# A change to a kernel

A Trainium2 kernel in Tile. Each change is traced through the code before it is run; then its result is given, and at the end why.

## The inputs

From the reference program:

~~~python
D_MODEL = 1024
BATCH = 1
SEQ = 256
DEPTH = 2
GRID_W = 64
CTX_LEN = 256
N_MIXERS = 2
N_MLA_LAYERS = (DEPTH + 1) // 2
N_GDN_LAYERS = DEPTH // 2
DEEPNORM_ALPHA = (2.0 * DEPTH) ** 0.25
DEEPNORM_BETA = (8.0 * DEPTH) ** -0.25
N_MOD = 6
LN_EPS = 1e-5
RMS_EPS = 1e-6
MLA_HEADS = D_MODEL // 128
MLA_Q_RANK = D_MODEL // 2
MLA_KV_RANK = D_MODEL // 4
MLA_NOPE = 128
MLA_ROPE = 64
MLA_V = 128
MLA_IN_W = MLA_Q_RANK + MLA_KV_RANK + MLA_ROPE
MLA_SCALE = (MLA_NOPE + MLA_ROPE) ** -0.5
Q_BLOCK = 128
ROPE_THETA = 10000.0
GDN_K_HEADS = D_MODEL // 128
GDN_V_HEADS = 2 * GDN_K_HEADS
GDN_DK = 128
GDN_DV = 128
GDN_KW = GDN_K_HEADS * GDN_DK
GDN_VW = GDN_V_HEADS * GDN_DV
GDN_QKV_W = 2 * GDN_KW + GDN_VW
GDN_IN_W = GDN_QKV_W + GDN_VW + 4 * GDN_V_HEADS
GDN_CONV = 5
CHUNK = 64
D_FF = int(math.ceil(8 * D_MODEL / 3 / 256)) * 256
kernel_name = 'hybrid_mla_gdn_dit_prefix_trunk'
_drawn_inputs = setup_inputs
def setup_inputs(seed: int = 0) -> dict:
    key = jax.random.key(seed)
    ks = jax.random.split(key, 24)
    f32 = jnp.float32
    def nrm(i, shape, std=1.0):
        return std * jax.random.normal(ks[i], shape, f32)
    D = D_MODEL
    nA, nB = N_MLA_LAYERS, N_GDN_LAYERS
    a_log = jnp.log(jax.random.uniform(ks[20], (nB, 2, GDN_V_HEADS), f32, 1.0, 16.0))
    dt = jnp.exp(jax.random.uniform(ks[21], (nB, 2, GDN_V_HEADS), f32, math.log(1e-3), math.log(1e-1)))
    dt_bias = dt + jnp.log(-jnp.expm1(-dt))
    return {
        'x': nrm(0, (BATCH, SEQ, D)),
        'c': nrm(1, (BATCH, D)),
        'ctx': nrm(2, (BATCH, CTX_LEN, D)),
        'c_ctx': nrm(3, (D,)),
        'w_mod': nrm(4, (DEPTH, D, N_MOD * D), D ** -0.5),
        'b_mod': nrm(5, (DEPTH, N_MOD * D), 0.01),
        'ln1_g': 1.0 + nrm(6, (DEPTH, D), 0.02),
        'ln1_b': nrm(7, (DEPTH, D), 0.01),
        'ln2_g': 1.0 + nrm(8, (DEPTH, D), 0.02),
        'ln2_b': nrm(9, (DEPTH, D), 0.01),
        'w_ffn_in': nrm(10, (DEPTH, D, 2 * D_FF), D ** -0.5),
        'w_ffn_out': nrm(11, (DEPTH, D_FF, D), DEEPNORM_BETA * D_FF ** -0.5),
        'mla_w_in': nrm(12, (nA, D, MLA_IN_W), D ** -0.5),
        'mla_q_norm': 1.0 + nrm(13, (nA, MLA_Q_RANK), 0.02),
        'mla_kv_norm': 1.0 + nrm(14, (nA, MLA_KV_RANK), 0.02),
        'mla_w_q_up': nrm(15, (nA, MLA_Q_RANK, MLA_HEADS * (MLA_NOPE + MLA_ROPE)), MLA_Q_RANK ** -0.5),
        'mla_w_kv_up': nrm(16, (nA, MLA_KV_RANK, MLA_HEADS * (MLA_NOPE + MLA_V)), MLA_KV_RANK ** -0.5),
        'mla_w_out': nrm(17, (nA, MLA_HEADS * MLA_V, D), DEEPNORM_BETA * (MLA_HEADS * MLA_V) ** -0.5),
        'gdn_w_in': nrm(18, (nB, D, GDN_IN_W), D ** -0.5),
        'gdn_conv': nrm(19, (nB, GDN_CONV, GDN_QKV_W), GDN_CONV ** -0.5),
        'gdn_a_log': a_log,
        'gdn_dt_bias': dt_bias,
        'gdn_norm': 1.0 + nrm(22, (nB, GDN_DV), 0.02),
        'gdn_w_out': nrm(23, (nB, GDN_VW, D), DEEPNORM_BETA * GDN_VW ** -0.5),
    }
def setup_inputs(seed=0):
    import zlib
    import numpy as np
    out = dict(_drawn_inputs(seed))
    spreads = {}
    factors = {'b_mod': 6.295,
     'ln1_b': 4.061,
     'ln2_b': 3.783,
     'mla_q_norm': 8.0,
     'mla_kv_norm': 8.0,
     'gdn_norm': 8.0}
    for name, (base, spread) in spreads.items():
        noise = np.random.default_rng([zlib.crc32(name.encode()), seed]).standard_normal(out[name].shape)
        drawn = base * np.exp(spread * noise) if base else spread * noise
        out[name] = jnp.asarray(drawn.astype(out[name].dtype))
    for name, factor in factors.items():
        out[name] = (out[name] * factor).astype(out[name].dtype)
    return out
~~~

## The kernel

This version passes the check below. Parts that the changes do not touch are left out, as marked.

~~~python
from collections import deque
from contextlib import ExitStack, nullcontext
import concourse.bass as bass
import concourse.tile as tile
from concourse import mybir
from concourse._compat import with_exitstack
F32 = mybir.dt.float32
F32R = mybir.dt.float32r
I32 = mybir.dt.int32
AF = mybir.ActivationFunctionType
ALU = mybir.AluOpType
AX = mybir.AxisListType.X
PSUM = bass.MemoryType.PSUM
P = 128
D = 1024
NB = D // P
TS = 256
T = 2 * TS
# ... lines 19 to 22 left out
RMS_EPS = 1e-6
# ... lines 24 to 32 left out
PC_BMOD = _take(96)
# ... lines 34 to 40 left out
NPAR = _off
# ... lines 42 to 50 left out
GC_CEN = _take(2 * P)
GC_AFT = _take(2 * P)
GC_MASK = _take(2 * P)
GC_CMASK = _take(64)
# ... lines 55 to 72 stand in the diff
def tile_trunk(ctx: ExitStack, tc: tile.TileContext, xT, params, consts, gconsts, wmod, w0, w1, out):
    nc = tc.nc
    V, S, G, PE = nc.vector, nc.scalar, nc.gpsimd, nc.tensor
    cp = ctx.enter_context(tc.tile_pool(name="cp", bufs=1))
    bp = ctx.enter_context(tc.tile_pool(name="bp", bufs=1))
    dr = ctx.enter_context(tc.tile_pool(name="dr", bufs=1, space=bass.MemoryType.DRAM))
    env = {}
    def open_pool(st, name, bufs=1, **kw):
        return st.enter_context(tc.tile_pool(name=name, bufs=bufs, reuse_waits="tile", **kw))
    def open_psum(st, name, **tags):
        env["ps"] = open_pool(st, name, space=PSUM)
        env["tags"] = tags
    def bank(name="bank", tag="bank"):
        tags = env["tags"]
        if tag not in tags:
            tag = "bank" if "bank" in tags else "pj"
        return env["ps"].tile([P, 512], F32, name=name, tag=tag, bufs=tags[tag])
    def after(ins):
        return nullcontext() if ins is None else tc.issue_after(ins.ins)
    par = cp.tile([P, NPAR], F32, name="par")
# ... lines 93 to 101 stand in the diff
            self.ready, self.raw, self.cur, self.pos = deque(), None, None, 4
        def fetch(self):
            i, half = divmod(self.next, 2)
            self.next += 1
            wp = env["wp"]
            if half == 0:
                self.raw = wp.tile([P, 1024], F32, name="raw", tag="raw", bufs=env["raw"])
                nc.sync.dma_start(out=self.raw, in_=self.dram[i])
            src = self.raw[:, 512 * half:512 * half + 512]
            hi = wp.tile([P, 512], F32R, name="whi", tag="whi")
            lo = wp.tile([P, 512], F32R, name="wlo", tag="wlo")
            E = G if i % env["pool_lo"] == 1 else V
            with tc.high_priority(SPLIT_FIRST):
# ... lines 115 to 123 stand in the diff
        def take(self, n=1):
            if self.pos >= 4:
                self.prefetch()
                self.cur, self.pos = self.ready.popleft(), 0
# ... lines 128 to 130 left out
    def mm3(ps_ap, a, b, first, last, **kw):
        PE.matmul(ps_ap, a[0], b[0], start=first, stop=False, **kw)
        PE.matmul(ps_ap, a[0], b[1], start=False, stop=False, **kw)
        return PE.matmul(ps_ap, a[1], b[0], start=False, stop=last, **kw)
# ... lines 135 to 143 stand in the diff
        n = len(rhs)
        for k, r in enumerate(rhs):
            for p in ps_aps:
                mm3(p, st.take(), r, k == 0, k == n - 1)
    def rsqrt8(src, f, eps, n, pool):
        t = pool.tile([P, n], F32, name="rs_t", tag=f"rs_t{n}", bufs=1)
        y = pool.tile([P, n], F32, name="rs_y", tag=f"rs_y{n}", bufs=2)
        a = src
        if f is not None:
            a = pool.tile([P, n], F32, name="rs_a", tag=f"rs_a{n}", bufs=1)
            V.tensor_scalar(a, src, f, eps, op0=ALU.mult, op1=ALU.add)
        V.tensor_scalar(y.bitcast(I32), a.bitcast(I32), -0.5, MAGIC, op0=ALU.mult, op1=ALU.add)
# ... lines 156 to 163 stand in the diff
        for i, sq in enumerate(sqs):
            for t in range(n // P):
                with after(first):
# ... lines 167 to 173 stand in the diff
            sl = slice(t * P, t * P + P)
            V.tensor_scalar(dg[:, sl], ident, y[:, t:t + 1], -float(D) / 8, op0=ALU.mult, op1=ALU.mult)
            PE.matmul(bc[:, sl], o_mean, dg[:, sl], start=True, stop=True)
        return bc[:, 0:n]
    sc = cp.tile([P, 16], F32, name="sc")
    cst = cp.tile([P, NB, 32], F32, name="cst")
# ... lines 180 to 183 left out
    S.activation(sc, craw, AF.Tanh, scale=0.5)
    V.scalar_tensor_tensor(sc, sc, 1.0, craw, op0=ALU.add, op1=ALU.mult)
    V.tensor_scalar(cst[:, :, 0:2], sc.rearrange("p (k s) -> p k s", s=2), 0.5, None, op0=ALU.mult)
    modv = [cp.tile([P, 48, 2], F32, name=f"modv{l}") for l in range(2)]
    env["mods"] = deque()
    def mod_part(l, js, i):
        pool, tag, bufs, tag2, bufs2, ptag = env["mraw"]
        e, half = divmod(i, 2)
        w = pool.tile([P, 1024], F32, name="mraw", tag=tag, bufs=bufs)
        nc.sync.dma_start(out=w, in_=wmod[l, js[e], half])
        if i == 0:
            env["mps"] = bank("modps", ptag)
        p = env["mps"]
        for b in range(4):
            PE.matmul(p[32 * b:32 * b + 32, e * TS:e * TS + TS], cst[:, 4 * half + b], w[:, b * TS:b * TS + TS],
                      start=half == 0, stop=half == 1, tile_position=(0, 32 * b))
        if i < 3:
            return
        m = pool.tile([P, 2 * TS], F32, name="modsb", tag=tag2, bufs=bufs2)
        S.activation(m, p, AF.Copy)
        for t in range(4):
            PE.matmul(p[:, 2 * t:2 * t + 2], m[:, t * P:t * P + P], fold, start=True, stop=True)
        for e, j in enumerate(js):
            o = PC_BMOD + l * 48 + 2 * j
            V.tensor_tensor(modv[l][:, 2 * j:2 * j + 2], p[:, 4 * e:4 * e + 4].rearrange("p (m s) -> p m s", m=2),
                            par[:, o:o + 2].unsqueeze(2).to_broadcast([P, 2, 2]), op=ALU.add)
# ... lines 210 to 222 stand in the diff
        o = PC_LN + l * 32 + i * 8
        return par[:, o:o + 8]
    def tok(s):
        return slice(s * TS, s * TS + TS)
# ... lines 227 to 230 left out
    def ln_mod(l, g, b, lm, c_shift, c_scale):
        s1 = cp.tile([P, 8, 2], F32, name="ln1s", tag="ln1s")
        A = cp.tile([P, 8, 2], F32, name="lnA", tag="lnA")
        B = cp.tile([P, 8, 2], F32, name="lnB", tag="lnB")
        V.tensor_scalar(s1, mod(lm, c_scale), 1.0, None, op0=ALU.add)
        V.tensor_tensor(A, s1, lnp(l, g).unsqueeze(2).to_broadcast([P, 8, 2]), op=ALU.mult)
        V.tensor_tensor(B, s1, lnp(l, b).unsqueeze(2).to_broadcast([P, 8, 2]), op=ALU.mult)
        V.tensor_tensor(B, B, mod(lm, c_shift), op=ALU.add)
        return A, B
    class Residual:
        def __init__(self, r, n, pool, base, quick=False):
# ... lines 242 to 245 left out
            sq = self.pool.tile([P, self.n], F32, name="lnsq", tag="lnsq", bufs=2)
            S.activation(sq, self.r[:, m], AF.Square)
            return sq
        def count(self, j, x, last):
            nt = self.n // P
            if self.st is None:
                self.st = bank("lnstat", env["lntags"][0])
            for t in range(nt):
                with after(self.first):
                    ins = PE.matmul(self.st[:, j * nt + t:j * nt + t + 1], x[:, t * P:t * P + P], o_mean[:, 0:1],
                                    start=self.first is None, stop=last, skip_group_check=True)
                self.first = self.first or ins
        def add(self, p, g, m, streams, first, final):
            r = self.r
            base = self.base if first else r
            for i, s in enumerate(streams):
                V.scalar_tensor_tensor(r[:, m, tok(i)], p[:, tok(i)], g[:, m, s:s + 1], base[:, m, tok(i)], op0=ALU.mult, op1=ALU.add)
            if not final:
                return
            if m == 0:
                mp = bank("lnshift", env["lntags"][1])
                PE.matmul(mp[:, :self.n], o_mean, r[:, 0], start=True, stop=True)
                S.activation(self.shift, mp[:, :self.n], AF.Copy, scale=float(NB))
                V.tensor_tensor(r[:, 0], r[:, 0], self.shift, op=ALU.subtract)
                V.tensor_tensor(base[:, 1:NB], base[:, 1:NB], self.shift.unsqueeze(1).to_broadcast([P, NB - 1, self.n]), op=ALU.subtract)
            if m == 1:
                self.E.tensor_tensor(self.sum, r[:, 0], r[:, 1], op=ALU.add)
                V.tensor_tensor(self.sqs, self.square(0), self.square(1), op=ALU.add)
            elif 1 < m < NB - 1:
# ... lines 275 to 321 stand in the diff
        return [(u[0][:, k, sl], u[1][:, k, sl]) for k in range(n)]
    def mla(st, banks, pool, hp):
        ckv = (pool.tile([P, 2, T], F32R, name="ckvh"), pool.tile([P, 2, T], F32R, name="ckvl"))
        cq2 = hp.tile([P, 8, T], F32R, name="cq", tag="r")
# ... lines 326 to 332 left out
            return pool.tile([P, 2, T], F32, name="A", tag="A", bufs=10)
# ... lines 334 to 342 left out
            def squares():
                for m in range(n):
                    sq = pool.tile([P, T], F32, name="lrsq", tag="lrsq", bufs=2)
                    S.activation(sq, raws[m // 2][:, m % 2], AF.Square)
                    yield sq
# ... lines 348 to 419 left out
                        mx = pool.tile([P, 1], F32, name="mx", tag="mx", bufs=4)
# ... lines 421 to 446 left out
    def swiglu(st, up, n, res, g, streams, pool, nparts):
        k = NFF // nparts
        for q in range(nparts):
# ... lines 450 to 463 left out
                V.tensor_tensor(sg, sg, pu, op=ALU.mult)
                split(sg, hid[0][:, f], hid[1][:, f])
            hp_ = parts(hid, k, slice(0, n))
            for m in range(NB):
# ... lines 468 to 474 stand in the diff
        upl = parts(u, NB, tok(1))
        def tl(shape, tag, bufs=1, dt=F32):
            return pool.tile(list(shape), dt, name=tag, tag=tag, bufs=bufs)
        mask = tl([P, 2, P], "mask")
# ... lines 479 to 489 left out
        XA = [tl([P, 8, 64], f"XA{i}") for i in range(2)]
        def big():
            return tl([P, 1024], "N", NBUF)
        b1, b2, b3 = big(), big(), big()
# ... lines 494 to 501 left out
        tp = bank("batp", "tp")
# ... lines 503 to 513 left out
        V.tensor_scalar(flat(beta), flat(beta), 1.0, None, op0=ALU.add)
        V.reciprocal(flat(beta), flat(beta))
        S.activation(e, yv, AF.Abs)
        S.activation(e, e, AF.Exp, scale=-1.0)
        V.tensor_scalar(s_, e, 2.0, None, op0=ALU.add)
        V.reciprocal(s_, s_)
        V.tensor_tensor(s_, s_, e, op=ALU.mult)
        V.tensor_tensor(s2, s_, s_, op=ALU.mult)
# ... lines 522 to 524 left out
        V.scalar_tensor_tensor(q_, q_, 1.0, s_, op0=ALU.add, op1=ALU.mult)
        V.tensor_scalar(q_, q_, 2.0, None, op0=ALU.mult)
        V.scalar_tensor_tensor(q_, yv, 0.0, q_, op0=ALU.max, op1=ALU.add)
# ... lines 528 to 545 left out
        tp = bank("gccT", "av")
# ... lines 547 to 552 left out
        def proj_bank(name):
            early[0] += 1
            return bank(name, ("pj", "ch", "pj", "ch", "ch")[early[0] % 5] if early[2] else "pj")
# ... lines 556 to 558 left out
        def conv(p, fb, ns, dst):
            n = ns * TS
            def v3(t):
                return t[:, 0:n].rearrange("p (s t) -> p s t", s=ns)
            pad = pads[npad[0] % 4][:, 0:ns]
            npad[0] += 1
            S.activation(pad[:, :, 2:2 + TS], p.rearrange("p (s t) -> p s t", s=ns), AF.Copy)
            at, th = tl([P, T], "acc", 2), v3(tl([P, T], "th", 2))
            acc = v3(at)
            def w(k):
                return cw[:, k, fb:fb + 1]
            S.activation(acc, pad[:, :, 0:TS], AF.Copy, scale=w(0))
            S.activation(th, pad[:, :, 4:4 + TS], AF.Copy, scale=w(4))
            G.tensor_tensor(acc, acc, th, op=ALU.add)
            for k in (1, 2, 3):
                V.scalar_tensor_tensor(acc, pad[:, :, k:k + TS], w(k), acc, op0=ALU.mult, op1=ALU.add)
            S.activation(th, acc, AF.Tanh)
            dst = th if dst is None else v3(dst)
            V.scalar_tensor_tensor(dst, th, 1.0, acc, op0=ALU.add, op1=ALU.mult)
            return dst.rearrange("p s t -> p (s t)"), at
        def squares(xs, dst):
            x, sq = xs
            n = x.shape[1]
            sq = sq[:, 0:n]
            S.activation(sq, x, AF.Square)
            p = turn_bank("ssq")
            for c in range(n // P):
                PE.matmul(p[:, c:c + 1], sq[:, c * P:c * P + P], o_one[:, 0:1], start=True, stop=True)
# ... lines 587 to 594 stand in the diff
                else:
# ... lines 596 to 620 stand in the diff
            s = groups[g]
            Dd = tl([P, 32, 32], "m")
            for b in range(4):
                nc.sync.dma_start(out=Dd[32 * b:32 * b + 32],
# ... lines 625 to 631 left out
            kk = tl([P, 8, 32], "kkc")
# ... lines 633 to 637 left out
            G.tensor_tensor(Dd, Dd, s["bh"].rearrange("p d k c e -> p (d k c e)").unsqueeze(2).to_broadcast([P, 32, 32]), op=ALU.mult)
# ... lines 639 to 661 left out
        def values(n):
# ... lines 663 to 669 left out
            for e_ in range(2):
                p = proj_bank("v")
                linear(st, p, up)
                vt_, _ = conv(p, 16 + 2 * n + e_, 2, None)
                tp = turn_bank("vt")
# ... lines 675 to 679 left out
        def decays(n):
            g, k = n // 2, n % 2
            s = groups[g]
            KT, QT, bh = s["KT"][:, k], s["QT"][:, k], s["bh"][:, :, k]
            N = []
            for d in range(2):
                n4 = big().rearrange("p (q t) -> p q t", q=8)
                nc.sync.dma_start(out=n4, in_=gdr[g, d, 8 * k:8 * k + 8].partition_broadcast(P))
                N.append(n4)
            for d in range(2):
                for i in range(0, 8, 4):
                    nv = N[d][:, i:i + 4]
# ... lines 692 to 705 stand in the diff
            for d in range(2):
                for q in range(8):
                    x = N[d][:, q]
                    V.scalar_tensor_tensor(x, kk[:, q // 2 * P:q // 2 * P + P], bh[:, d, q // 2, q % 2:q % 2 + 1], x, op0=ALU.mult, op1=ALU.mult)
            units.setdefault(n, {}).update(N=N, at=at)
        def invert(n):
            g, k = n // 2, n % 2
            yb, xb_ = tl([P, 2, 8, 32], "yb", 2), tl([P, 2, 8, 32], "xb", 2)
# ... lines 714 to 717 left out
            N, X = units[n]["N"], XA[n % 2]
            if n < 2:
                G.memset(X, 0.0)
            B = [slice(32 * b, 32 * b + 32) for b in range(4)]
            H = [slice(0, 64), slice(64, 128)]
            tb = ((0, 1, 2, 3), (3, 2, 1, 0))
            for b in range(4):
                place(X[B[b], :, B[b % 2]], xb_[B[b], b // 2])
            def qv(p, n):
                return p[:, 0:8 * n].rearrange("p (q i) -> p q i", q=8)
            p = qv(bank("T32", "inv"), 32)
            for q in range(8):
                for d in range(2):
                    for a, b in (tb[d][0:2], tb[d][2:4]):
                        PE.matmul(p[B[b], q], N[d][B[a], q, B[b]], xb_[B[a], d, q], start=True, stop=True, tile_position=(32 * a, 32 * b))
            t = tl([P, 8, 32], "t32", 2)
            S.activation(t, p, AF.Copy, scale=-1.0)
# ... lines 735 to 751 stand in the diff
                    PE.matmul(p[H[1 - d], q], N[d][H[d], q, H[1 - d]], X[H[d], q], start=True, stop=True, tile_position=(64 * d, 64 - 64 * d))
            t = tl([P, 8, 64], "t64", 2)
            S.activation(t, p, AF.Copy, scale=-1.0)
            p = qv(bank("Y64", "inv"), 64)
# ... lines 756 to 760 left out
        def scan(n):
            g, k = n // 2, n % 2
            s, un = groups[g], units[n]
            N, at, Kt, Vt = un["N"], un["at"], un["Kt"], un["Vt"]
            KT, QT, bh, bd = s["KT"][:, k], s["QT"][:, k], s["bh"][:, :, k], s["bd"][:, :, k]
# ... lines 766 to 768 left out
            av = avb.rearrange("p (c e n) -> p c e n", c=2, e=2)
            opened = None
            order = ((0, 1, 2, 3), (1, 0, 3, 2))
            for t in range(4):
                for d in range(2):
                    c = order[d][t]
                    cs = slice(c * P, c * P + P)
                    Sk = Sm[d].rearrange("p e n -> p (e n)")
                    rr = Vt[:, c]
                    def tkn(x, e_):
                        return x[:, d, n, c, e_:e_ + 1]
                    if t > 0:
                        ks = bank("ks", "ch")
                        PE.matmul(ks[:, :TS], KT[:, cs], Sk, start=True, stop=True)
                        if c >= 2:
                            PE.matmul(ks[:, TS:], QT[:, (c - 2) * P:(c - 2) * P + P], Sk, start=True, stop=True)
                        rr = tl([P, 2, P], "rr", 3)
                        for e_ in range(2):
                            V.scalar_tensor_tensor(rr[:, e_], ks[:, e_ * P:e_ * P + P], tkn(neg, e_), Vt[:, c, e_], op0=ALU.mult, op1=ALU.add)
                    pw = bank("pw", "ch")
# ... lines 789 to 804 stand in the diff
                        for e_ in range(2):
                            S.activation(w[:, e_], pw[:, e_ * P:e_ * P + P], AF.Copy, scale=bh[:, d, c, e_:e_ + 1])
                        for e_ in range(2):
                            with after(opened):
                                ins = PE.matmul(av[:, c - 2, e_], at[:, d, c - 2, e_], w[:, e_],
# ... lines 810 to 821 left out
        def finish(ns):
            s, k0, nu = groups[ns[0] // 2], ns[0] % 2, len(ns)
            ss = tl([P, 2, 4], "oss", 2)[:, 0:nu]
            for k, n in enumerate(ns):
                o = units[n]["o"].rearrange("p c e n -> p (c e) n")
                for a in range(4):
                    S.activation(tl([P, P], "osq"), o[:, a], AF.Square, accum_out=ss[:, k, a:a + 1])
# ... lines 829 to 835 stand in the diff
            for k, n in enumerate(ns):
                o = units[n]["o"]
                ov = o.rearrange("p c e n -> p (c e) n")
                V.tensor_tensor(ov, ov, fac[:, k].unsqueeze(2).to_broadcast([P, 4, P]), op=ALU.mult)
                zt = tl([P, 2, TS], "zt", 2)
                nc.sync.dma_start(out=zt, in_=zdr[:, 2 * n:2 * n + 2])
                tp = bank("oT", "tp" if n in (4, 5) else "ch")
                for e_ in range(2):
                    for c in range(2):
                        PE.transpose(tp[:, e_ * TS + c * P:e_ * TS + c * P + P], o[:, c, e_], ident)
                zf = zt.rearrange("p a t -> p (a t)")
                V.scalar_tensor_tensor(zf, tp, gn, zf, op0=ALU.mult, op1=ALU.mult)
                if n < 6:
# ... lines 849 to 855 stand in the diff
                    sl = b[:, m % 2 * TS:m % 2 * TS + TS]
                    with after(ins):
# ... lines 858 to 865 stand in the diff
            for i in range(2):
                with after(ins):
                    ins = linear(st, p[:, i * TS:i * TS + TS], upl)
            th, zt = tl([P, T], "th", 2), tl([P, 2, TS], "zt", 2)
# ... lines 870 to 872 left out
        y, ob = [], []
        def output(i):
            if i == 0:
                y.extend(new_u((P, 16, TS)))
                ob.extend([bank("out", t), None] for t in ("pj", "pj", "tp", "inv"))
            for n in range(*(OUT_PARTS[i] if i < 2 else (0, 0)), 2):
                yz = tl([P, 2, TS], "zt", 2)
# ... lines 880 to 901 stand in the diff
    open_psum(pa, "ps0", lr=7, md=1)
    banks = [bank("lr", "lr") for _ in range(7)]
    with tc.tile_pool(name="xin", bufs=1, reuse_waits="tile") as xp:
        x0 = xp.tile([P, NB, T], F32, name="x0")
        mods_in(xp, 8)
        u = new_u()
        A = cp.tile([P, 8, 2], F32, name="lnA", tag="lnA")
# ... lines 909 to 935 left out
    ln = open_pool(l0, "ln0")
    h = hp.tile([P, NB, T], F32, name="h")
    nc.sync.dma_start(out=h, in_=xT)
    g = gate(0, 2)
# ... lines 940 to 961 stand in the diff
        env["wp"], env["ahead"], env["pool_lo"], env["raw"] = wp1, 4, 2, 3
        st1.prefetch()
        env.update(old)
    env["last"] = next_layer
    with tc.tile_pool(name="ffn0", bufs=1, reuse_waits="tile") as pool:
        swiglu(st0, parts(u), T, res, g, (0, 1), pool, 2)
# ... lines 968 to 977 stand in the diff
    linears(st1, head, parts(u))
# ... lines 979 to 985 stand in the diff
    h = rp.tile([P, NB, TS], F32, name="h1")
    nc.sync.dma_start(out=h, in_=hl)
# ... lines 988 to 1000 stand in the diff
    env["lntags"] = ("bank", "bank")
    g = gate(1, 5)
    res = Residual(rp.tile([P, NB, TS], F32, name="r1", tag="r1"), TS, rp, h)
# ... lines 1004 to 1013 stand in the diff
            nc.sync.dma_start(out=out[:, fb - 1:fb + 1], in_=res.r[:, fb - 1:fb + 1])
    pd.close()
    l1.close()
def _blk(w, k, m):
# ... lines 1018 to 1049 left out
    return L + _ffn_blocks(ffn_in, ffn_out, 2)
def _layer1_blocks(np, wi, w_out, ffn_in, ffn_out):
    L = []
    for k in range(8):
        L += [np.concatenate([wi[k * P:(k + 1) * P, 6144:6208], np.zeros((P, 64), np.float32)], axis=1), _blk(wi, k, 8), _blk(wi, k, 9)]
# ... lines 1055 to 1061 stand in the diff
            ms += [32 + 2 * i, 33 + 2 * i]
    for m in ms:
        L += [_blk(wi, k, m) for k in range(8)]
    for k0, k1 in OUT_PARTS:
# ... lines 1066 to 1081 left out
    inv = np.float32(10000.0) ** (-(np.float32(2.0) * np.arange(f, dtype=np.float32)) / np.float32(32.0))
# ... lines 1083 to 1099 left out
        at = slice(d * P, d * P + P)
# ... lines 1101 to 1112 left out
    par = np.zeros((P, NPAR), np.float32)
# ... lines 1114 to 1132 left out
_OUT = (P, NB, TS)
def kernel(**inputs):
# ... lines 1135 to 1142 left out
    for name, a in given.items():
        arrays[f"in_{name}_dram"] = a
        args.append(nc.dram_tensor(f"in_{name}_dram", a.shape, _mybir.dt.from_np(a.dtype), kind="ExternalInput").ap())
    args.append(nc.dram_tensor("out_0_dram", _OUT, _mybir.dt.from_np(np.dtype("float32")), kind="ExternalOutput").ap())
# ... lines 1147 to 1151 left out
~~~

## The check

Each version is built for the chip and then run in the instruction-level simulator with its race detector on. The run must end, and the outputs must be finite and agree with the reference within bounds. A version can fail by a data race, a semaphore race, a deadlock, NaN or inf, wrong values, a read of memory that it has not written, or a refusal by the build. The simulator fills memory that was never written with NaN and refuses most reads of bytes that still belong to an earlier tile. Tile gives a tile its slot at its first write; tiles of one tag take their slots in the order in which the code first writes them, while other ready work may be reordered; a deadlock over slots is found when the kernel is built.

## Change 1, to the kernel above

~~~diff
--- before.py
+++ after.py
@@ -55,18 +55,18 @@
 NGC = _off
 FFN_HEAD = 2
 GDN_STEPS = []
-for _x in """keys0 base0 values0 keys1 base1 decays0 invert0 values1 decays1 invert1 gates0 gates1 keys2 base2
-        scan0 decays2 invert2 values2 gates2 gates3 scan1 decays3 invert3 values3 keys3 base3 gates4
+for _x in """keys0 base0 queries0 values0 keys1 base1 queries1 decays0 invert0 values1 decays1 invert1 gates0 gates1 keys2 base2 queries2
+        scan0 decays2 invert2 values2 gates2 gates3 scan1 decays3 invert3 values3 keys3 base3 queries3 gates4
         scan2 finish0 decays4 invert4 values4 gates5 scan3 decays5 invert5 values5 gates6
         scan4 finish1 decays6 invert6 values6 gates7 scan5 decays7 invert7 values7 finish2 scan6 out0
         scan7 out1 last6 out2 last7""".split():
     GDN_STEPS.append((_x[:-1], int(_x[-1])))
 OUT_PARTS = ((0, 8), (8, 12), (12, 14), (14, 16))
 URGENT = dict(scan=2000, invert=1500)
-BASE_V = (0,)
+BASE_V = (0, 1)
 NBUF = 6
+LN1_MODS = 3
 SPLIT_FIRST = 150
-MODS_AT = {1: 2, 2: 2, 3: 2, 4: 2}
 def f32(ap):
     return ap.bitcast(F32)
 @with_exitstack
@@ -93,9 +93,10 @@
     nc.scalar.dma_start(out=par, in_=params)
     ident = cp.tile([P, P], F32, name="ident")
     nc.scalar.dma_start(out=ident, in_=consts[:, CC_ID:CC_ID + P])
-    o_mean, o_one, o_eighth = (cp.tile([P, P], F32, name=n) for n in ("o_mean", "o_one", "o_eighth"))
-    for t, v in ((o_mean, 1.0 / D), (o_one, 1.0), (o_eighth, -0.125)):
+    o_mean, o_one, i_eighth = (cp.tile([P, P], F32, name=n) for n in ("o_mean", "o_one", "i_eighth"))
+    for t, v in ((o_mean, 1.0 / D), (o_one, 1.0)):
         G.memset(t, v)
+    V.tensor_scalar(i_eighth, ident, -0.125, None, op0=ALU.mult)
     class Stream:
         def __init__(self, dram):
             self.dram, self.n, self.next = dram, 2 * dram.shape[0], 0
@@ -115,9 +116,11 @@
                 S.activation(hi, src, AF.Copy)
                 E.tensor_tensor(lo, src, f32(hi), op=ALU.subtract)
             self.ready.append((hi, lo))
-            for _ in range(env["mods_each"]):
+            a, b = env["mods_rate"]
+            for _ in range(a if self.next % b == 0 else 0):
                 if env["mods"]:
-                    mod_part(*env["mods"].popleft())
+                    f, *x = env["mods"].popleft()
+                    f(*x)
         def prefetch(self):
             while len(self.ready) < env["ahead"] and self.next < self.n:
                 self.fetch()
@@ -135,9 +138,11 @@
     def split(src, hi, lo):
         S.activation(hi, src, AF.Copy)
         V.tensor_tensor(lo, src, f32(hi), op=ALU.subtract)
-    def linear(st, ps_ap, rhs):
+    def linear(st, ps_ap, rhs, midway=None):
         n = len(rhs)
         for k, r in enumerate(rhs):
+            if k == n // 2 and midway:
+                midway()
             ins = mm3(ps_ap, st.take(), r, k == 0, k == n - 1)
         return ins
     def linears(st, ps_aps, rhs):
@@ -156,8 +161,8 @@
         for c in (1.0, 0.25, 0.0625):
             V.tensor_tensor(t, y, y, op=ALU.mult)
             V.scalar_tensor_tensor(t, t, c, a, op0=ALU.mult, op1=ALU.mult)
-            V.scalar_tensor_tensor(y, t, -3.0, y, op0=ALU.add, op1=ALU.mult)
-        return a, y
+            ins = V.scalar_tensor_tensor(y, t, -3.0, y, op0=ALU.add, op1=ALU.mult)
+        return a, y, ins
     def rms_rows(sqs, nblk, n, eps, pool, tag="bank"):
         v = bank("ssum", tag)
         first = None
@@ -167,7 +172,7 @@
                     ins = PE.matmul(v[:, t:t + 1], sq[:, t * P:t * P + P], o_mean[:, 0:1],
                                     start=first is None, stop=(i == nblk - 1), skip_group_check=True)
                 first = first or ins
-        _, y = rsqrt8(v[:, 0:n // P], float(D) / (nblk * P), eps, n // P, pool)
+        _, y, _ = rsqrt8(v[:, 0:n // P], float(D) / (nblk * P), eps, n // P, pool)
         dg = pool.tile([P, n], F32, name="rs_d", tag="rs_d", bufs=1)
         bc = bank("rstd", tag)
         for t in range(n // P):
@@ -210,13 +215,41 @@
     def mod_pair(l, *js):
         for i in range(4):
             mod_part(l, js, i)
+    def mod_sums(l, q, i):
+        pool = env["msum"]
+        w = pool.tile([P, 4, TS], F32, name="mraw", tag="mraw", bufs=2)
+        nc.sync.dma_start(out=w.rearrange("p b n -> p (b n)"), in_=wmod[l, 2 * q + i // 2, i % 2])
+        if i == 0:
+            env["macc"] = pool.tile([P, 2, 2, TS], F32, name="macc", tag="macc", bufs=1)
+        acc = env["macc"]
+        for b in range(4):
+            for s in range(2):
+                x, f = acc[:, s, i // 2], cst[:, 4 * (i % 2) + b, s:s + 1]
+                if b + i % 2 == 0:
+                    V.tensor_scalar(x, w[:, b], f, None, op0=ALU.mult)
+                else:
+                    V.scalar_tensor_tensor(x, w[:, b], f, x, op0=ALU.mult, op1=ALU.add)
+        if i < 3:
+            return
+        p = bank("modps", "md")
+        for b in range(4):
+            PE.matmul(p[32 * b:32 * b + 32, 0:TS], o_one[:, 0:32], acc[:, b // 2, b % 2], start=True, stop=True, tile_position=(0, 32 * b))
+        m = pool.tile([P, 2 * TS], F32, name="modsb", tag="modsb", bufs=1)[:, 0:TS]
+        S.activation(m, p[:, 0:TS], AF.Copy)
+        for t in range(2):
+            PE.matmul(p[:, 4 * t:4 * t + 4], m[:, t * P:t * P + P], ident[:, 0:P:32], start=True, stop=True)
+        o = PC_BMOD + l * 48 + 4 * q
+        V.tensor_tensor(modv[l][:, 4 * q:4 * q + 4].rearrange("p (h t) s -> p h t s", h=2),
+                        p[:, 0:8].rearrange("p (t s h) -> p h t s", t=2, s=2),
+                        par[:, o:o + 4].rearrange("p (h t) -> p h t", h=2).unsqueeze(3).to_broadcast([P, 2, 2, 2]), op=ALU.add)
     def pairs(l, q0, q1):
-        return [(l, (2 * q, 2 * q + 1), i) for q in range(q0, q1) for i in range(4)]
-    def mods_in(pool, bufs):
-        env["mraw"] = (pool, "mraw", bufs, "modsb", 1, "md")
+        return [(mod_part, l, (2 * q, 2 * q + 1), i) for q in range(q0, q1) for i in range(4)]
+    def mods_in(pool, bufs, bufs2=1, tag="md"):
+        env["mraw"] = (pool, "mraw", bufs, "modsb", bufs2, tag)
     def flush_mods():
         while env["mods"]:
-            mod_part(*env["mods"].popleft())
+            f, *x = env["mods"].popleft()
+            f(*x)
     def mod(l, c):
         return modv[l][:, 8 * c:8 * c + 8]
     def lnp(l, i):
@@ -275,47 +308,43 @@
                 self.E.tensor_tensor(self.sum, self.sum, r[:, m], op=ALU.add)
                 V.tensor_tensor(self.sqs, self.sqs, self.square(m), op=ALU.add)
             elif m == NB - 1:
-                self.count(0, self.sum, False)
-                self.count(1, self.sqs, False)
                 self.count(0, r[:, m], True)
                 self.count(1, self.square(m), True)
+        def count_sums(self):
+            self.count(0, self.sum, False)
+            self.count(1, self.sqs, False)
         def normalize(self):
             n, nt, pool, st = self.n, self.n // P, self.pool, self.st
             mv, var = (pool.tile([P, nt], F32, name=x, tag=x, bufs=1) for x in ("lnmean", "lnvar"))
-            S.activation(mv, st[:, 0:nt], AF.Copy)
+            V.tensor_copy(mv, st[:, 0:nt])
             V.tensor_tensor(var, mv, mv, op=ALU.mult)
             V.tensor_tensor(var, st[:, nt:2 * nt], var, op=ALU.subtract)
             V.tensor_scalar(var, var, 0.0, LN_EPS, op0=ALU.max, op1=ALU.add)
-            out = []
-            def spread(x, ones, E):
-                dg = pool.tile([P, nt, P], F32, name="lndiag", tag="lnsq", bufs=2)
-                E.tensor_tensor(dg, ident.unsqueeze(1).to_broadcast([P, nt, P]), x.unsqueeze(2).to_broadcast([P, nt, P]), op=ALU.mult)
+            def spread(x, diag):
                 bc = bank("lnbc", env["lntags"][1])
                 for t in range(nt):
-                    PE.matmul(bc[:, t * P:t * P + P], ones, dg[:, t], start=True, stop=True)
+                    PE.matmul(bc[:, t * P:t * P + P], x[:, t:t + 1].to_broadcast([P, P]), diag, start=True, stop=True)
                 return bc[:, 0:n]
-            mb = spread(mv, o_one, G)
-            _, y = rsqrt8(var, None, 0.0, nt, pool)
-            return mb, spread(y, o_eighth, V)
-    def make_u(r, mb, rs, A, B, u, streams, pool):
-        done = [None, None]
+            mb = spread(mv, ident)
+            _, y, ins = rsqrt8(var, None, 0.0, nt, pool)
+            return mb, spread(y, i_eighth), ins
+    def make_uh(r, mb, rs, ins, A, B, u, streams, pool, l, g, b, hh, sl):
+        done = [ins, ins]
+        f = pool.tile([P, rs.shape[1]], F32, name="rstd", tag="lnshift", bufs=1)
+        S.activation(f, rs, AF.Copy)
         for fb in range(NB):
             with after(done[-2]):
                 V.tensor_tensor(r[:, fb], r[:, fb], mb, op=ALU.subtract)
             for i, s in enumerate(streams):
-                sl = tok(i)
-                a, b = A[:, fb, s:s + 1], B[:, fb, s:s + 1]
+                ts, x, y = tok(i), A[:, fb, s:s + 1], B[:, fb, s:s + 1]
                 w = pool.tile([P, TS], F32, name="uw", tag="uw", bufs=2)
-                ins = V.scalar_tensor_tensor(w, r[:, fb, sl], a, rs[:, sl], op0=ALU.mult, op1=ALU.mult)
-                S.activation(u[0][:, fb, sl], w, AF.Identity, bias=b)
-                V.scalar_tensor_tensor(u[1][:, fb, sl], w, b, f32(u[0][:, fb, sl]), op0=ALU.add, op1=ALU.subtract)
+                ins = V.scalar_tensor_tensor(w, r[:, fb, ts], x, rs[:, ts] if fb == 0 else f[:, ts], op0=ALU.mult, op1=ALU.mult)
+                S.activation(u[0][:, fb, ts], w, AF.Identity, bias=y)
+                V.scalar_tensor_tensor(u[1][:, fb, ts], w, y, f32(u[0][:, fb, ts]), op0=ALU.add, op1=ALU.subtract)
             done.append(ins)
-    def make_h(l, g, b, r, rs, hh, sl, pool):
-        f = pool.tile([P, rs.shape[1]], F32, name="rstd", tag="lnshift", bufs=1)
-        S.activation(f, rs, AF.Copy)
         for fb in range(NB):
             G.tensor_tensor(hh[:, fb], r[:, fb, sl], f[:, sl], op=ALU.mult)
-            G.tensor_scalar(hh[:, fb], hh[:, fb], lnp(l, g)[:, fb:fb + 1], lnp(l, b)[:, fb:fb + 1], op0=ALU.mult, op1=ALU.add)
+            S.activation(hh[:, fb], hh[:, fb], AF.Identity, scale=lnp(l, g)[:, fb:fb + 1], bias=lnp(l, b)[:, fb:fb + 1])
     def new_u(shape=(P, NB, T)):
         return (bp.tile(list(shape), F32R, name="uhi", tag="uhi"), bp.tile(list(shape), F32R, name="ulo", tag="ulo"))
     def parts(u, n=NB, sl=slice(0, T)):
@@ -468,7 +497,7 @@
                 if q == nparts - 1 and m == NB - 2:
                     env["last"]()
                 p = bank("ffo")
-                linear(st, p[:, :n], hp_)
+                linear(st, p[:, :n], hp_, res.count_sums if q == nparts - 1 and m == NB - 1 else None)
                 res.add(p, g, m, streams, q == 0, q == nparts - 1)
     def gdn(st, u, head, pool):
         up = parts(u)
@@ -587,8 +616,8 @@
             V.tensor_scalar(dst, p[:, 0:n // P], RMS_EPS, None, op0=ALU.add)
         groups = {}
         def keys(g):
-            KT, QT = tl([P, 2, T], "KT", 3), tl([P, 2, TS], "QT", 3)
-            ss = tl([P, 12], "ss", 2)
+            KT = tl([P, 2, T], "KT", 3)
+            ss = tl([P, 8], "ss", 2)
             for k in range(2):
                 if g == 0:
                     p = head[1 + k]
@@ -596,25 +625,31 @@
                     p = proj_bank("k")
                     linear(st, p, up)
                 squares(conv(p, 8 + 2 * g + k, 2, KT[:, k]), ss[:, 4 * k:4 * k + 4])
-            for k in range(2):
-                p = proj_bank("q")
-                linear(st, p[:, :TS], upl)
-                squares(conv(p[:, :TS], 2 * g + k, 1, QT[:, k]), ss[:, 8 + 2 * k:10 + 2 * k])
-            ka, r8 = rsqrt8(ss, None, 0.0, 12, pool)
-            irk, rk2 = tl([P, 2, 4], "irk", 3), tl([P, 8], "rk2", 2)
-            V.scalar_tensor_tensor(irk.rearrange("p k c -> p (k c)"), r8[:, 0:8], -0.125, ka[:, 0:8], op0=ALU.mult, op1=ALU.mult)
-            V.reciprocal(rk2, ka[:, 0:8])
-            rq, rq2 = tl([P, 2, 2], "rq", 3), tl([P, 2, 2], "rq2", 3)
-            q8 = r8[:, 8:12]
-            V.tensor_scalar(rq.rearrange("p k c -> p (k c)"), q8, 128 ** -0.5 / 64, None, op0=ALU.mult)
-            V.scalar_tensor_tensor(rq2.rearrange("p k c -> p (k c)"), q8, 1.0 / (64 * 128 * 128), q8, op0=ALU.mult, op1=ALU.mult)
+            rk2 = tl([P, 8], "rk2", 2)
+            V.reciprocal(rk2, ss)
             bh, bd = tl([P, 2, 2, 4, 2], "bh", 3), tl([P, 2, 2, 4, 2], "bd", 3)
             gu = slice(2 * g, 2 * g + 2)
             def kc(t):
                 return t.rearrange("p d k c e -> p d (k c) e")
             V.tensor_tensor(kc(bh), kc(beta[:, :, gu]), rk2.unsqueeze(1).unsqueeze(3).to_broadcast([P, 2, 8, 2]), op=ALU.mult)
             V.tensor_tensor(kc(bd), kc(bh), kc(edec[:, :, gu]), op=ALU.mult)
-            groups[g] = dict(KT=KT, QT=QT, irk=irk, rq=rq, rq2=rq2, bh=bh, bd=bd)
+            groups[g] = dict(KT=KT, ss=ss, bh=bh, bd=bd)
+        def queries(g):
+            QT = tl([P, 2, TS], "QT", 3)
+            ss = tl([P, 12], "ssq", 2)
+            for k in range(2):
+                p = proj_bank("q")
+                linear(st, p[:, :TS], upl)
+                squares(conv(p[:, :TS], 2 * g + k, 1, QT[:, k]), ss[:, 8 + 2 * k:10 + 2 * k])
+            V.tensor_copy(ss[:, 0:8], groups[g]["ss"])
+            ka, r8, _ = rsqrt8(ss, None, 0.0, 12, pool)
+            irk = tl([P, 2, 4], "irk", 3)
+            V.scalar_tensor_tensor(irk.rearrange("p k c -> p (k c)"), r8[:, 0:8], -0.125, ka[:, 0:8], op0=ALU.mult, op1=ALU.mult)
+            rq, rq2 = tl([P, 2, 2], "rq", 3), tl([P, 2, 2], "rq2", 3)
+            q8 = r8[:, 8:12]
+            V.tensor_scalar(rq.rearrange("p k c -> p (k c)"), q8, 128 ** -0.5 / 64, None, op0=ALU.mult)
+            V.scalar_tensor_tensor(rq2.rearrange("p k c -> p (k c)"), q8, 1.0 / (64 * 128 * 128), q8, op0=ALU.mult, op1=ALU.mult)
+            groups[g].update(QT=QT, irk=irk, rq=rq, rq2=rq2)
         def place(dst, src):
             G.tensor_scalar(dst, src, 1.0, 0.0, op0=ALU.mult, op1=ALU.add)
         def base(g, E):
@@ -692,14 +727,14 @@
                     G.tensor_tensor(nv, nv, mask[:, d].unsqueeze(1).to_broadcast([P, 4, P]), op=ALU.add)
                     for q in range(i, i + 4):
                         S.activation(N[d][:, q], N[d][:, q], AF.Exp, bias=ngc[:, d, n, q // 2, q % 2:q % 2 + 1])
-            qk = bank("qk", "pj")
+            qk = bank("qk", "inv")
             for c in range(2):
                 PE.matmul(qk[:, c * P:c * P + P], KT[:, TS + c * P:TS + c * P + P], QT[:, c * P:c * P + P], start=True, stop=True)
             at = tl([P, 2, 2, 2, P], "at", 2)
             for d in range(2):
                 V.tensor_tensor(at[:, d], qk[:, 0:TS].rearrange("p (c t) -> p c t", c=2).unsqueeze(2).to_broadcast([P, 2, 2, P]),
                                 N[d][:, 4:8].rearrange("p (c e) t -> p c e t", c=2), op=ALU.mult)
-            kk = bank("kk", "pj")
+            kk = bank("kk", "inv")
             for c in range(4):
                 x = KT[:, c * P:c * P + P]
                 PE.matmul(kk[:, c * P:c * P + P], x, x, start=True, stop=True)
@@ -735,17 +770,19 @@
             for d in range(2):
                 for b in range(4):
                     place(N[d][B[b], :, B[b]], yb[B[b], d])
-            pb = bank("Y32", "inv")
+            ps = []
             for d in range(2):
-                p = qv(pb[:, TS * d:TS * d + TS], 32)
+                ps.append(qv(bank("Y32", "inv"), 32))
                 a0, b0, a1, b1 = tb[d]
                 for q in range(8):
-                    PE.matmul(p[B[b0], q], yb[B[b0], d, q], t[B[b0], q], start=True, stop=True, tile_position=(32 * b0, 32 * b0))
-                    PE.matmul(p[B[a0], q], t[B[b0], q], yb[B[b0], d, q], start=True, stop=True, tile_position=(32 * b0, 32 * a0))
-                    PE.matmul(p[B[a1], q], t[B[b1], q], yb[B[b1], d, q], start=True, stop=True, tile_position=(32 * b1, 32 * a1))
-                S.activation(X[B[b0], :, B[a0 % 2]], p[B[b0]], AF.Copy)
-                V.tensor_copy(N[d][B[a0], :, B[b0]], p[B[a0]])
-                V.tensor_copy(N[d][B[a1], :, B[b1]], p[B[a1]])
+                    PE.matmul(ps[d][B[b0], q], yb[B[b0], d, q], t[B[b0], q], start=True, stop=True, tile_position=(32 * b0, 32 * b0))
+                    PE.matmul(ps[d][B[a0], q], t[B[b0], q], yb[B[b0], d, q], start=True, stop=True, tile_position=(32 * b0, 32 * a0))
+                    PE.matmul(ps[d][B[a1], q], t[B[b1], q], yb[B[b1], d, q], start=True, stop=True, tile_position=(32 * b1, 32 * a1))
+            for d in range(2):
+                a0, b0, a1, b1 = tb[d]
+                S.activation(X[B[b0], :, B[a0 % 2]], ps[d][B[b0]], AF.Copy)
+                V.tensor_copy(N[d][B[a0], :, B[b0]], ps[d][B[a0]])
+                V.tensor_copy(N[d][B[a1], :, B[b1]], ps[d][B[a1]])
             p = qv(bank("T64", "inv"), 64)
             for q in range(8):
                 for d in range(2):
@@ -789,16 +826,17 @@
                     for e_ in range(2):
                         PE.matmul(pw[:, e_ * P:e_ * P + P], N[d][:, 2 * c + e_], rr[:, e_], start=True, stop=True)
                     if t < 3:
+                        kd = pw[:, TS:]
                         wd = tl([P, 2, P], "wd", 3)
                         for e_ in range(2):
                             S.activation(wd[:, e_], pw[:, e_ * P:e_ * P + P], AF.Copy, scale=bd[:, d, c, e_:e_ + 1])
-                        PE.matmul(pw[:, TS:], Kt[:, c], wd.rearrange("p e n -> p (e n)"), start=True, stop=True)
+                        PE.matmul(kd, Kt[:, c], wd.rearrange("p e n -> p (e n)"), start=True, stop=True)
                         if t == 0:
-                            S.activation(Sk, pw[:, TS:], AF.Copy)
+                            S.activation(Sk, kd, AF.Copy)
                         else:
                             for e_ in range(2):
                                 V.scalar_tensor_tensor(Sm[d][:, e_], Sm[d][:, e_], tkn(egl, e_),
-                                                       pw[:, TS + e_ * P:TS + e_ * P + P], op0=ALU.mult, op1=ALU.add)
+                                                       kd[:, e_ * P:e_ * P + P], op0=ALU.mult, op1=ALU.add)
                     if c >= 2:
                         w = tl([P, 2, P], "w", 2)
                         first = t == 2
@@ -829,7 +867,7 @@
             ks = slice(k0, k0 + nu)
             sv = ss.rearrange("p k (c e) -> p (k c) e", e=2)
             V.tensor_tensor(sv, sv, s["rq2"][:, ks].rearrange("p k c -> p (k c)").unsqueeze(2).to_broadcast([P, 2 * nu, 2]), op=ALU.mult)
-            _, y8 = rsqrt8(ss.rearrange("p k a -> p (k a)"), 1.0, RMS_EPS, 4 * nu, pool)
+            _, y8, _ = rsqrt8(ss.rearrange("p k a -> p (k a)"), 1.0, RMS_EPS, 4 * nu, pool)
             fac = tl([P, 2, 4], "fac", 2)[:, 0:nu]
             V.tensor_tensor(fac.rearrange("p k (c e) -> p (k c) e", e=2), y8.rearrange("p (a e) -> p a e", e=2),
                             s["rq"][:, ks].rearrange("p k c -> p (k c)").unsqueeze(2).to_broadcast([P, 2 * nu, 2]), op=ALU.mult)
@@ -849,7 +887,7 @@
                     nc.sync.dma_start(out=ydr[:, 2 * n:2 * n + 2], in_=zt)
                 else:
                     split(zt, y[0][:, 2 * n:2 * n + 2], y[1][:, 2 * n:2 * n + 2])
-        def project(k0, k1, out_block=None):
+        def project(k0, k1, out_block=None, midway=None):
             for m in range(NB):
                 b, ins = ob[m // 2]
                 for k in range(k0, k1):
@@ -858,8 +896,11 @@
                         first = mm3(sl, st.take(), (y[0][:, k], y[1][:, k]), ins is None, k == 15, skip_group_check=True)
                     if ins is None:
                         ins = ob[m // 2][1] = first
-                if k1 == 16:
-                    out_block(m, ob[m // 2][0][:, m % 2 * TS:m % 2 * TS + TS])
+                if k1 == 16 and m % 2:
+                    for i in (m - 1, m):
+                        if i == NB - 1:
+                            midway()
+                        out_block(i, b[:, i % 2 * TS:i % 2 * TS + TS])
         def gates(n):
             p = proj_bank("z")
             ins = None
@@ -880,22 +921,17 @@
                 nc.sync.dma_start(out=yz, in_=ydr[:, n:n + 2])
                 split(yz, y[0][:, n:n + 2], y[1][:, n:n + 2])
             project(*OUT_PARTS[i])
-        work = dict(keys=keys, base=lambda g: base(g, V if g in BASE_V else G), values=values, decays=decays, invert=invert, scan=scan,
+        work = dict(keys=keys, queries=queries, base=lambda g: base(g, V if g in BASE_V else G), values=values, decays=decays, invert=invert, scan=scan,
                     gates=gates, out=output, finish=lambda g: finish([2 * g, 2 * g + 1]), last=lambda n: finish([n]))
-        env["mraw"] = (pool, "N", NBUF, "acc", 2, "inv")
-        mods = deque(range(4, 12))
-        for n_, (step, i) in enumerate(GDN_STEPS):
-            for _ in range(MODS_AT.get(n_, 0)):
-                q = 2 * mods.popleft()
-                mod_pair(1, q, q + 1)
+        for step, i in GDN_STEPS:
             early[2] &= step != "scan"
             with tc.high_priority(URGENT[step]) if step in URGENT else nullcontext():
                 work[step](i)
-        return lambda out_block: project(*OUT_PARTS[3], out_block)
+        return lambda *x: project(*OUT_PARTS[3], *x)
     st0, st1 = Stream(w0), Stream(w1)
     l0, l1 = ExitStack(), ExitStack()
-    env["wp"] = open_pool(l0, "wp0", 6)
-    env["ahead"], env["pool_lo"], env["raw"], env["mods_each"] = 6, 4, 4, 2
+    env["wp"] = open_pool(l0, "wp0", 5)
+    env["ahead"], env["pool_lo"], env["raw"], env["mods_rate"] = 5, 4, 4, (2, 1)
     env["lntags"] = ("bank", "bank")
     rp = open_pool(l0, "rp0")
     pa = ExitStack()
@@ -940,22 +976,22 @@
     res = Residual(rp.tile([P, NB, T], F32, name="r", tag="r"), T, ln, h)
     op = parts(o)
     mx = ExitStack()
-    mods_in(open_pool(mx, "mx"), 8)
+    mods_in(open_pool(mx, "mx"), 10)
     for m in range(NB):
         p = bank("mo")
-        linear(st0, p, op)
+        linear(st0, p, op, res.count_sums if m == NB - 1 else None)
         res.add(p, g, m, (0, 1), True, True)
     A, B = ln_mod(0, 0, 1, 0, 3, 4)
     u = new_u()
-    mb, rs = res.normalize()
-    for x in pairs(1, 0, 4):
-        mod_part(*x)
+    mb, rs, ins = res.normalize()
+    env["mods"].extend(pairs(1, 0, LN1_MODS))
+    flush_mods()
     mx.close()
-    make_u(res.r, mb, rs, A, B, u, (0, 1), ln)
-    make_h(0, 0, 1, res.r, rs, h, slice(0, T), ln)
+    make_uh(res.r, mb, rs, ins, A, B, u, (0, 1), ln, 0, 0, 1, h, slice(0, T))
     g = gate(0, 5)
     res = Residual(rp.tile([P, NB, T], F32, name="r", tag="r"), T, ln, h)
-    mods_in(env["wp"], 2)
+    env["msum"], env["mods_rate"] = env["wp"], (1, 2)
+    env["mods"].extend((mod_sums, 1, q, i) for q in range(LN1_MODS, 12) for i in range(4))
     wp1 = open_pool(l1, "wp1", 4, side="right")
     def next_layer():
         old = dict(env)
@@ -968,10 +1004,9 @@
     flush_mods()
     A, B = ln_mod(0, 2, 3, 1, 0, 1)
     u = new_u()
-    mb, rs = res.normalize()
-    make_u(res.r, mb, rs, A, B, u, (0, 1), ln)
+    mb, rs, ins = res.normalize()
     hl = dr.tile([P, NB, TS], F32, name="hl_dram")
-    make_h(0, 2, 3, res.r, rs, h[:, :, 0:TS], tok(1), ln)
+    make_uh(res.r, mb, rs, ins, A, B, u, (0, 1), ln, 0, 2, 3, h[:, :, 0:TS], tok(1))
     nc.sync.dma_start(out=hl, in_=h[:, :, 0:TS])
     env["wp"], env["ahead"], env["pool_lo"], env["raw"] = wp1, 4, 2, 3
     head = [bank("head") for _ in range(3)]
@@ -979,7 +1014,7 @@
     pb_.close()
     l0.close()
     pc = ExitStack()
-    open_psum(pc, "psC", pj=2, tp=1, inv=1, ch=3, av=1)
+    open_psum(pc, "psC", pj=2, tp=1, inv=2, ch=2, av=1)
     with tc.tile_pool(name="gdn", bufs=1, reuse_waits="tile") as pool:
         last = gdn(st1, u, head, pool)
     rp = open_pool(l1, "rp1")
@@ -988,13 +1023,12 @@
     g = gate(1, 2)
     res = Residual(rp.tile([P, NB, TS], F32, name="r1", tag="r1"), TS, rp, h, True)
     env["lntags"] = ("av", "ch")
-    last(lambda m, p: res.add(p, g, m, (1,), True, True))
+    last(lambda m, p: res.add(p, g, m, (1,), True, True), res.count_sums)
     env["wp"], env["ahead"], env["pool_lo"], env["raw"] = open_pool(l1, "wp2", 6), 6, 8, 4
     A, B = ln_mod(1, 0, 1, 1, 3, 4)
     u = new_u()
-    mb, rs = res.normalize()
-    make_u(res.r, mb, rs, A, B, u, (1,), rp)
-    make_h(1, 0, 1, res.r, rs, h, tok(0), rp)
+    mb, rs, ins = res.normalize()
+    make_uh(res.r, mb, rs, ins, A, B, u, (1,), rp, 1, 0, 1, h, tok(0))
     pc.close()
     pd = ExitStack()
     open_psum(pd, "psD", bank=8)
@@ -1004,10 +1038,16 @@
     env["last"] = lambda: None
     with tc.tile_pool(name="ffn1", bufs=1, reuse_waits="tile") as pool:
         swiglu(st1, parts(u, NB, tok(0)), TS, res, g, (1,), pool, 1)
-    mb, rs = res.normalize()
+    mb, rs, ins = res.normalize()
+    ms = rp.tile([P, TS], F32, name="mean")
+    S.activation(ms, mb, AF.Copy)
+    for fb in range(4, NB):
+        G.tensor_tensor(res.r[:, fb], res.r[:, fb], ms, op=ALU.subtract)
     for fb in range(NB):
         o = res.r[:, fb]
-        V.tensor_tensor(o, o, mb, op=ALU.subtract)
+        if fb < 4:
+            with after(ins):
+                V.tensor_tensor(o, o, mb, op=ALU.subtract)
         V.scalar_tensor_tensor(o, o, lnp(1, 2)[:, fb:fb + 1], rs, op0=ALU.mult, op1=ALU.mult)
         S.activation(o, o, AF.Identity, bias=lnp(1, 3)[:, fb:fb + 1])
         if fb % 2:
@@ -1055,7 +1095,9 @@
     ms = []
     for step, i in GDN_STEPS:
         if step == "keys":
-            ms += ([8 + 2 * i, 9 + 2 * i] if i else []) + [2 * i, 2 * i + 1]
+            ms += [8 + 2 * i, 9 + 2 * i] if i else []
+        elif step == "queries":
+            ms += [2 * i, 2 * i + 1]
         elif step == "values":
             ms += [16 + 2 * i, 17 + 2 * i]
         elif step == "gates":
~~~

### Trace

1. Diff in order.
   - GDN_STEPS gains `queriesN` after each `baseN`; BASE_V = (0, 1); LN1_MODS = 3; MODS_AT goes.
   - `o_eighth` becomes `i_eighth`, a scaled identity.
   - `fetch` runs mods by `env["mods_rate"]`, entries now (function, args).
   - `linear` gets `midway`. `rsqrt8` returns its last instruction.
   - New `mod_sums`, tags mraw/macc/modsb, bank "md".
   - Residual: `count_sums`; `spread` broadcasts x as stationary operand; make_u and make_h merge into `make_uh`.
   - `keys` splits into `keys` and `queries`, new tag ssq.
   - qk and kk move to bank "inv"; Y32 takes two banks; `kd` is an alias.
   - `project` delays out_block to odd m.
   - wp0 bufs 6 to 5; mx mraw 8 to 10; psC inv 1 to 2, ch 3 to 2.
   - Final norm splits the subtract between G and V. Host weight order follows the steps.

2. Does `mod_sums` compute what `mod_part` did? For i=0, `b + i % 2 == 0` holds only at b=0, so `V.tensor_scalar` writes acc[:, s, 0] for s=0,1; b=1..3 accumulate. At i=1, b=0 gives 1, so it accumulates k-blocks 4..7. i=2 starts acc[:, s, 1] fresh, i=3 finishes it. Every byte is written before it is read. Four matmuls put s=b//2, e=b%2 on partitions 32b..32b+31, each K=128, M=32, one column tile each. Then `ident[:, 0:P:32]` picks rows 0, 32, 64, 96: column 4t+b = 4t+2s+e. The view "(t s h) -> h t s" with h=e agrees. The target column 4q+2h+t equals the old 2j+t with j=2q+e, and the bias view is "(h t)". The V add has one PSUM input. Values agree.

3. Is layer 1 covered? `pairs(1, 0, 3)` gives columns 0..11; mod_sums for q=3..11 gives 12..47. `flush_mods()` stands before `ln_mod(0, 2, 3, 1, 0, 1)`. All 48 are written before that first read.

4. `next_layer` saves `old = dict(env)`, prefetches st1, then `env.update(old)`. Could a mod_sums group straddle it, so that `env["macc"]` reverts to an older tile? There are 36 parts, one per two fetches, needing about 72. NFF = 2816/128 = 22; up-projection takes 22·2·8 = 352 blocks, 88 fetches; output 22·8 = 176 blocks, 44 fetches. `env["last"]()` runs at q=1, m=6, with 22 blocks, under 6 fetches, remaining. About 126 fetches have happened, so the deque is empty. No stale macc is reachable.

5. Space of wp0. Before: whi+wlo 6·4 KiB, raw 16, mraw 8, modsb 2 = 50 KiB. After: 20+16+8+2+macc 4 = 50. mx grows by 8 KiB; the lines that would give the total there are left out, so no sum can be formed.

6. `spread`: out[i,j] = sum over k of x[k]·diag[k,j] = x[j]·diag[j,j]. With ident this is the mean; with i_eighth it is -y/8. rsqrt8 multiplies by about -2 three times, so -0.125 is right. The stationary operand has a zero free step in fp32; the Trainium skill does not say that this is barred. Its partitions still come from dim 0. `i_eighth` is written by V after the ident DMA. Any other use of `o_eighth` would be in left-out lines.

7. `count_sums`: at m == NB-1, k == n//2, the sum and sqs of r[0..6] are counted with `last=False`; sum was last updated in `add` at m=6, traced earlier. The first count opens the lnstat group with start=True; r[7] and its square close it in `add`. The lnstat bank differs from the bank p being accumulated, so neither start flag clears the other's bits (the Trainium skill's PSUM page: a clear reaches only its own bank). In `project`, m=7 gives out_block(6), midway, out_block(7): sum includes r[6]. `b` is the same bank for both. The order is sound.

8. `make_uh`: f takes tag lnshift, whose shift tile was last read at m=0. `rs` from PSUM at fb=0, f afterwards, equal values. done=[ins, ins] puts the first subtractions behind the last rsqrt8 step on V; that step depends only on var, not on the subtracted r, so no cycle. hh reads r after its subtract. `S.activation` with [P,1] scale and bias in place is legal. In the final norm G reads `ms`, an SBUF copy of mb, so G never touches PSUM; each fb has exactly one subtract.

9. In psC, mb and rs hold two "ch" banks together, and ch is now 2. The lnshift bank on ch was read at m=0 and is free. Does anything else of ch come between them? make_uh opens no bank. It fits exactly.

10. Scan with ch=2, by hand: t=0 d=0 pw; d=1 pw; t=1 d=0 ks waits for the first pw, whose readers (wd, kd) need no later ch bank; pw waits for the second pw; d=1 ks waits for the ks read by rr. Each release depends only on earlier work. `finish` oT on ch comes after the scan that feeds it. Total 2+1+2+2+1 = 8 banks. Lines 805 to 821 and turn_bank are left out in part.

11. inv=2. decays: qk, kk; invert: T32, Y32 twice, T64, Y64. Both Y32 banks are first written after T32 was copied to t; T64 waits for ps[0]'s three copies, which need no later inv bank. qk waits for `at` (2 bufs), i.e. for scan(n-2), traced before decays(n): decays2 follows scan0, decays7 follows scan5. `out0` takes one inv bank after invert7. In each Y32 bank, row tile b0 writes quadrants b0 and a0, row tile b1 writes a1: no quadrant has two row tiles, and only those three quadrants are read.

12. keys/queries. keys writes ss[:, 0:8], takes `V.reciprocal(rk2, ss)`; formerly ka was ss itself (f None), so the same. queries fills ss columns 8..11 by squares and 0..7 by copy before rsqrt8 reads 12. Tag ss has 2 bufs, freed by the copy in queries of the same group, before the next-but-one keys. queries3 rewrites rq's slot of group 0 while finish0, traced later, still reads it: the rq write waits for finish0's reads of it, which need scan0 and scan1 and nothing of queries3; only rq, rq2 and their consumers of group 3 are held. base now runs before irk and rq exist; its printed lines read only bh, and lines 625 to 631, 633 to 637 and 639 to 661 are left out.

13. Weight order: keys emits 8+2i, 9+2i (none for 0, served by head), queries emits 2i, 2i+1; the kernel consumes k blocks in keys and q blocks in queries; base consumes none in the printed lines. The streams agree.

14. Weighing: no printed line leads to a failure. The riskiest new access is `V.tensor_copy(ss[:, 0:8], groups[g]["ss"])` with the split irk, closed by the step order keys, base, queries, values. What remains is unseen: mx space and base's omitted reads. The forecast is a pass.

Verdict before the run: it passes the check (chance of passing: 77 in 100).

### Result

The version passed the check.

## Why change 1 passed

A near version failed with a data race:

~~~text
PsumBankConflict: PSUM bank conflict (core 0): PE WRITE(Y32_7200) and the earlier PE WRITE(Y32_7200) both use PSUM bank 1, partitions 64-95, and nothing orders them: the earlier instruction is PE instruction #3856 and engine PE is only synchronized with PE instructions through #3829. PSUM collision: two Tensor Engine matmuls from different row tiles (stationary operands at SBUF partitions 96 and 64, tiling mode 32x32) write the same PSUM bank quadrant (partitions 64-95 and 64-95) without ordering. The PE array runs different row tiles of one tiling mode concurrently; on trn2 this is NRT error 1004 (PSUM_COLLISION) at 4 or more fp32 columns per matmul and silently wrong sums at 1-2 columns.
[cut]
~~~

From that version to this one:

~~~diff
--- before.py
+++ after.py
@@ -771,7 +771,7 @@
                 for b in range(4):
                     place(N[d][B[b], :, B[b]], yb[B[b], d])
-            pb = bank("Y32", "inv")
-            ps = [qv(pb[:, TS * d:TS * d + TS], 32) for d in range(2)]
+            ps = []
             for d in range(2):
+                ps.append(qv(bank("Y32", "inv"), 32))
                 a0, b0, a1, b1 = tb[d]
                 for q in range(8):
@@ -818,4 +818,6 @@
                         ks = bank("ks", "ch")
                         PE.matmul(ks[:, :TS], KT[:, cs], Sk, start=True, stop=True)
+                        if c >= 2:
+                            PE.matmul(ks[:, TS:], QT[:, (c - 2) * P:(c - 2) * P + P], Sk, start=True, stop=True)
                         rr = tl([P, 2, P], "rr", 3)
                         for e_ in range(2):
@@ -824,8 +826,6 @@
                     for e_ in range(2):
                         PE.matmul(pw[:, e_ * P:e_ * P + P], N[d][:, 2 * c + e_], rr[:, e_], start=True, stop=True)
-                    if c >= 2:
-                        PE.matmul(ks[:, TS:], QT[:, (c - 2) * P:(c - 2) * P + P], Sk, start=True, stop=True)
                     if t < 3:
-                        kd = pw[:, TS:] if t == 0 else ks[:, :TS]
+                        kd = pw[:, TS:]
                         wd = tl([P, 2, P], "wd", 3)
                         for e_ in range(2):
@@ -892,6 +892,4 @@
                 b, ins = ob[m // 2]
                 for k in range(k0, k1):
-                    if midway and m == NB - 1 and k == k1 - 1:
-                        midway()
                     sl = b[:, m % 2 * TS:m % 2 * TS + TS]
                     with after(ins):
@@ -901,4 +899,6 @@
                 if k1 == 16 and m % 2:
                     for i in (m - 1, m):
+                        if i == NB - 1:
+                            midway()
                         out_block(i, b[:, i % 2 * TS:i % 2 * TS + TS])
         def gates(n):
~~~

The easiest place to break is `invert`. The change runs the Y32 matmuls of both `d` before any evacuation, and `ps.append(qv(bank("Y32", "inv"), 32))` gives each `d` its own bank.

The rule comes from the message and the skill's PSUM page: two TensorE writes from different row tiles of one tiling mode must not meet unordered in one bank and quadrant.

With `tb = ((0, 1, 2, 3), (3, 2, 1, 0))`, `d=0` has b1=3, a1=2: stationary at partition 96, output at 64-95. `d=1` has b0=2: stationary at 64, output also at 64-95. The near version put both in `pb = bank("Y32", "inv")` at different columns. The message names exactly these row tiles (96 and 64) and partitions 64-95.

Inside one bank, row tile b0 writes quadrants b0 and a0, and row tile b1 writes a1, so no quadrant has two.

The kernel before the change also shared `pb`. There `d=0`'s `S.activation` and two `V.tensor_copy` stood before `d=1`'s matmuls, and same-bank ordering between engines made the latter wait.

The skill also quotes AWS barring different row tiles from one whole bank. The checker objects per quadrant, so its pass does not settle that for a chip (not run).

The trace in hindsight. Step 11 decided it: "no quadrant has two row tiles", recounted for both `d`, is true, and one bank per `d` keeps the pairs apart. It did not set out the cross-`d` collision that a shared bank would bring, and step 14 ranked the `ss` copy as riskiest instead.



Recounted: 88 and 44 fetches in step 4, 50 KiB on both sides in step 5, 8 banks in step 10.

Step 10 rests partly on left-out lines, since the readers of `ks[:, TS:]` are not printed. So do step 12's reading of `base` and step 5's open mx total. The pass settles these doubts for the build and simulator, as it does step 6's zero-step stationary operand; none is settled for a chip.

To carry over. When a change moves PSUM evacuations behind a later group of tiled matmuls, list row tile and output quadrant for every matmul now unordered in one bank. Columns apart do not help if two row tiles of one tiling mode share a quadrant.
